# A change to a kernel

A Trainium2 kernel in raw Bass. Each change is traced through the code before it is run; then its result is given, and at the end why.

## The inputs

From the reference program:

~~~python
D_MODEL = 2048
BATCH = 1
SEQ = 256
DEPTH = 1
HEAD_DIM = 64
SWA_Q_HEADS = D_MODEL // (2 * HEAD_DIM)
SWA_KV_HEADS = max(1, SWA_Q_HEADS // 8)
SWA_GROUP = SWA_Q_HEADS // SWA_KV_HEADS
SWA_WINDOW = 128
SWA_BLOCK = 128
MOBA_HEADS = D_MODEL // (2 * HEAD_DIM)
MOBA_BLOCK = 256
MOBA_TOPK = 3
MOBA_Q_CHUNK = 32
N_HEADS = SWA_Q_HEADS + MOBA_HEADS
D_SWA = SWA_Q_HEADS * HEAD_DIM
D_SWA_KV = SWA_KV_HEADS * HEAD_DIM
D_MOBA = MOBA_HEADS * HEAD_DIM
D_MIX = D_SWA + D_MOBA
D_QKV = D_SWA + 2 * D_SWA_KV + 3 * D_MOBA
SPLIT_POINTS = [D_SWA, D_SWA + D_SWA_KV, D_SWA + 2 * D_SWA_KV,
                D_SWA + 2 * D_SWA_KV + D_MOBA, D_SWA + 2 * D_SWA_KV + 2 * D_MOBA]
REL_BUCKETS = 32
REL_MAX_DISTANCE = 2048
N_GROUPS = 4
EXPERTS_PER_GROUP = 8
N_EXPERTS = N_GROUPS * EXPERTS_PER_GROUP
D_EXPERT = 512
EXPERT_TOPK = 2
EPS = 1e-6
NEG = -1e30
SCALE = 1.0 / math.sqrt(HEAD_DIM)
kernel_name = 'hybrid_swa_sink_moba_hmoe_adaln'
_drawn_inputs = setup_inputs
def setup_inputs(seed: int = 0) -> dict:
    key = jax.random.key(seed)
    ks = jax.random.split(key, 20)
    def nrm(k, shape, scale):
        return jax.random.normal(k, shape, jnp.float32) * scale
    d = D_MODEL
    return {
        'x': nrm(ks[0], (BATCH, SEQ, d), 1.0),
        'c': nrm(ks[1], (BATCH, d), 1.0),
        'rel_bias': nrm(ks[2], (REL_BUCKETS, N_HEADS), 0.5),
        'w_ada': nrm(ks[3], (DEPTH, d, 6 * d), 0.5 * d ** -0.5),
        'b_ada': nrm(ks[4], (DEPTH, 6 * d), 0.1),
        'norm1_g': 1.0 + nrm(ks[5], (DEPTH, d), 0.02),
        'norm2_g': 1.0 + nrm(ks[6], (DEPTH, d), 0.02),
        'w_qkv': nrm(ks[7], (DEPTH, d, D_QKV), d ** -0.5),
        'attn_sinks': nrm(ks[8], (DEPTH, SWA_Q_HEADS), 0.5),
        'swa_out_g': 1.0 + nrm(ks[9], (DEPTH, D_SWA), 0.02),
        'moba_out_g': 1.0 + nrm(ks[10], (DEPTH, D_MOBA), 0.02),
        'w_o': nrm(ks[11], (DEPTH, D_MIX, d), D_MIX ** -0.5),
        'w_group': nrm(ks[12], (DEPTH, d, N_GROUPS), d ** -0.5),
        'b_group': nrm(ks[13], (DEPTH, N_GROUPS), 0.01),
        'w_expert_router': nrm(ks[14], (DEPTH, d, N_EXPERTS), d ** -0.5),
        'b_expert_router': nrm(ks[15], (DEPTH, N_EXPERTS), 0.01),
        'w_gate': nrm(ks[16], (DEPTH, N_EXPERTS, d, D_EXPERT), d ** -0.5),
        'w_up': nrm(ks[17], (DEPTH, N_EXPERTS, d, D_EXPERT), d ** -0.5),
        'w_down': nrm(ks[18], (DEPTH, N_EXPERTS, D_EXPERT, d), D_EXPERT ** -0.5),
        'final_g': 1.0 + nrm(ks[19], (d,), 0.02),
    }
def setup_inputs(seed=0):
    import zlib
    import numpy as np
    out = dict(_drawn_inputs(seed))
    spreads = {}
    factors = {'norm1_g': 6.597,
     'norm2_g': 4.979,
     'attn_sinks': 8.0,
     'swa_out_g': 8.0,
     'moba_out_g': 8.0,
     'b_group': 8.0,
     'b_expert_router': 27.238,
     'final_g': 8.372}
    for name, (base, spread) in spreads.items():
        noise = np.random.default_rng([zlib.crc32(name.encode()), seed]).standard_normal(out[name].shape)
        drawn = base * np.exp(spread * noise) if base else spread * noise
        out[name] = __import__('jax').numpy.asarray(drawn.astype(out[name].dtype))
    for name, factor in factors.items():
        out[name] = (out[name] * factor).astype(out[name].dtype)
    return out
~~~

## The kernel

This version passes the check below. Parts that the changes do not touch are left out, as marked.

~~~python
import math
from contextlib import ExitStack
import numpy as np
import concourse.bass as bass
from concourse import mybir
F32 = mybir.dt.float32
I32 = mybir.dt.int32
ALU = mybir.AluOpType
ACT = mybir.ActivationFunctionType
AX = mybir.AxisListType
P = 128
D = 2048
T = 256
H = T // P
KT = D // P
HD = 64
NHA, NHB = 16, 16
NH = NHA + NHB
KVA = 2
# ... lines 20 to 22 left out
G, EPG = 4, 8
# ... lines 24 to 27 left out
EPS = 1e-6
NEG = -1e30
LOW = -3.0e38
SCALE = 1.0 / math.sqrt(HD)
# ... lines 32 to 39 stand in the diff
EXP_CHUNKS = 6
# ... lines 41 to 51 left out
GU_END = [k + 4 for k in GU_AT]
DN_END = [k + 2 for k in DN_AT]
C_ID, C_TRI, C_ONE = 0, P, 2 * P
# ... lines 55 to 61 left out
def constants():
# ... lines 63 to 74 left out
    bad = np.zeros((NH, UL), np.float32)
    bad[:NHA, (dist < 0) | (dist >= WINDOW)] = NEG
    bad[NHA:, dist < 0] = NEG
# ... lines 78 to 108 stand in the diff
    qkv_v = w_qkv[0].rearrange("(t p) n -> p t n", p=P)
    wo_v = w_o[0].rearrange("(t p) n -> p t n", p=P)
# ... lines 111 to 115 left out
    with ExitStack() as ctx:
        def sb(name, n, dt=F32):
            return ctx.enter_context(nc.sbuf_tensor(name, [P, n], dt))
        def sem(name):
            return ctx.enter_context(nc.semaphore(name))
        ring = sb("ring", RING * SLOT)
        r12 = sb("r12", 2 * H * D + SLOTS)
        r1, r2 = r12[:, 0:H * D], r12[:, H * D:2 * H * D]
# ... lines 124 to 134 stand in the diff
        def slot(s):
            return ring[:, s * SLOT:(s + 1) * SLOT]
        x0 = r1.rearrange("p (h n) -> p h n", h=H)
# ... lines 138 to 144 stand in the diff
        hTc = r12[:, 0:KT * PAIRS].rearrange("p (k n) -> p k n", n=PAIRS)
# ... lines 146 to 161 stand in the diff
        RT0 = o
        yd = W[:, 0:D]
        EQ = W[:, 2048:2560].rearrange("p (h n) -> p h n", h=H)
# ... lines 165 to 174 left out
        ident = cst[:, C_ID:C_ID + P]
        rev = cst[:, C_REV:C_REV + P]
        tri = cst[:, C_TRI:C_TRI + P]
        ones = cst[:, C_ONE:C_ONE + P]
        iota = cst[:, C_IOTA:C_IOTA + SLOTS]
# ... lines 180 to 191 stand in the diff
        esink = small(NHA * 2).rearrange("p (h t) -> p h t", t=2)
        part = small(H * WO_CHUNKS).rearrange("p (h c) -> p h c", h=H)
        posx, gatex = (small(H * (E + 4)).rearrange("p (h e) -> p h e", h=H) for _ in range(2))
# ... lines 195 to 209 left out
        R_gm, R_v1, R_v2, R_m, R_e2, R_w1 = (rt(H) for _ in range(6))
        R_mem, R_dst = rt(H, E), rt(H, E)
        R_d1, R_d2 = rt(H), rt(H)
# ... lines 213 to 224 stand in the diff
        aff_act, aff_dve = sem("aff_act"), sem("aff_dve")
        silu_e, silu_c = sem("silu_e"), sem("silu_c")
        accd, mod_ps, mod_ok, mod_out, mod_in = sem("accd"), sem("mod_ps"), sem("mod_ok"), sem("mod_out"), sem("mod_in")
        qkv_ok = sem("qkv_ok")
        s_ps, lg_ok, nm_ok, p_ok, sum_ok = sem("s_ps"), sem("lg_ok"), sem("nm_ok"), sem("p_ok"), sem("sum_ok")
# ... lines 230 to 232 left out
        x1_ok, x1_ss, xr_ok = sem("x1_ok"), sem("x1_ss"), sem("xr_ok")
# ... lines 234 to 242 left out
        cnt_ps, cnt_ok, base_ps, base_ok, gat_ok, win_ok, pairs_in, pad_ok, shift_ok = (
            sem("cnt_ps"), sem("cnt_ok"), sem("base_ps"), sem("base_ok"), sem("gat_ok"), sem("win_ok"),
            sem("pairs_in"), sem("pad_ok"), sem("shift_ok"))
        fg_in = sem("fg_in")
        fin_in, f_ss, f_ms, f_rt, f_r, o_ok, o_out = (sem("fin_in"), sem("f_ss"), sem("f_ms"), sem("f_rt"),
# ... lines 248 to 256 stand in the diff
                n[0] += 1
# ... lines 258 to 310 stand in the diff
                    t0 = (k // 2) * (KT // 2)
                    return (slot(s).rearrange("p (t n) -> p t n", n=FE), v[e, :, t0:t0 + KT // 2, :])
# ... lines 313 to 319 stand in the diff
                dst, src = expert_chunk(4 * (m // 24) + i, k, (S0 + m) % RING)
                sp.dma_start(dst, src).then_inc(landed[(S0 + m) % RING], 16)
            def final_gain():
                sp.dma_start(fgb, bass.AP(final_g.tensor, final_g.offset, [[0, P], [1, D]])).then_inc(fg_in, 16)
# ... lines 324 to 342 left out
            sp.wait_ge(o_out, 16 * 2 * H)
        @block.gpsimd
        def _(pool):
            pool.dma_start(line, line_d).then_inc(line_in, 16)
# ... lines 347 to 360 stand in the diff
                    pool.dma_start(wr[:, :, 0:G], w_group[0].rearrange("(p t) n -> p t n", t=KT)).then_inc(rw_in, 16)
                    pool.dma_start(wr[:, :, G:NR], w_router[0].rearrange("(p t) n -> p t n", t=KT)).then_inc(rw_in, 16)
# ... lines 363 to 369 stand in the diff
                if pt_ not in (G1, G2):
                    dst = {SH2: B2, SC2: A2}[pt_]
                    pool.dma_start(dst, m_scr[pt_].rearrange("(p t) -> p t", t=KT)).then_inc(mod_in, 16)
# ... lines 373 to 393 left out
        def _(act):
# ... lines 395 to 398 left out
            for h in range(H):
                if h:
                    act.wait_ge(ss_ok, h)
                A.activation(junk, x0[:, h, :], ACT.Square, accum_out=ssum[:, h:h + 1]).then_inc(ss_ok, 1)
            act.wait_ge(ms_ok, 1)
            A.activation(rstd, rstd, ACT.Sqrt).then_inc(rt_ok, 1)
            for i in range(0, KT // 2, 2):
# ... lines 406 to 442 stand in the diff
                             accum_out=psum_[:, h, 0:1])
                last = A.activation(L[:, h % 4, T:384], L[:, h % 4, T:384], ACT.Exp, bias=nmx[:, h, 1:2],
# ... lines 445 to 448 left out
            def pt_evac(h):
# ... lines 450 to 452 left out
                A.activation(PT[:, h % 4, :], PS[:, 2 + h % 2, 0:384], ACT.Copy).then_inc(pt_ok, 1)
            def squares(b):
                act.wait_ge(y_ok, b + 1)
# ... lines 456 to 462 stand in the diff
                    exps(h)
                if 2 <= h < NH + 2:
# ... lines 465 to 472 left out
            for cc in range(WO_CHUNKS):
                act.wait_ge(x1_ok, cc + 1)
                for h in range(H):
                    last = A.activation(sq[:, h * CW:(h + 1) * CW], x1[:, h, cc * CW:(cc + 1) * CW],
                                        ACT.Square, accum_out=part[:, h, cc:cc + 1])
                last.then_inc(x1_ss, 1)
                if cc < WO_CHUNKS - 1:
# ... lines 480 to 486 stand in the diff
                    t = 2 * i + r
                    last = A.activation(h2T[:, t, :], PS[:, i % 4, r * T:(r + 1) * T], ACT.Identity,
                                        scale=A2[:, t:t + 1], bias=B2[:, t:t + 1])
                last.then_inc(tr_act, 1)
# ... lines 491 to 542 left out
        def _(dve):
# ... lines 544 to 558 left out
            for h in range(H):
                V.tensor_scalar(idr[:, h * P:(h + 1) * P], ident, rstd[:, h:h + 1], None, ALU.mult).then_inc(id_ok, 1)
            for i in range(1, KT // 2, 2):
# ... lines 562 to 614 stand in the diff
                V.tensor_tensor_reduce(out=L[:, h % 4, T:384], in0=PS[:, h % 2, T:384], in1=B[:, P:T], scale=1.0,
                                       scalar=low, op0=ALU.add, op1=ALU.max, accum_out=nmx[:, h, 1:2]).then_inc(lg_ok, 1)
                dve.wait_ge(lg_ok, h + 1)
                V.tensor_scalar(nmx[:, h, :], nmx[:, h, :], -1.0, None, ALU.mult).then_inc(nm_ok, 1)
# ... lines 619 to 642 left out
            dve.wait_ge(y_ok, NH // 2)
            for b in range(KT):
                i = b // (KT // 2)
# ... lines 646 to 662 stand in the diff
            dve.wait_ge(rt_ok, 2)
            link(V.reciprocal(rstd, rstd))
            for h in range(H):
# ... lines 666 to 680 stand in the diff
            dve.wait_ge(rt_ps, 1)
            dve.wait_ge(mod_out, 16 * 4)
# ... lines 683 to 823 left out
        def _(pe):
# ... lines 825 to 827 left out
            def transposes(rows, done_act, done_dve):
                for i in range(KT // 2):
# ... lines 830 to 833 left out
                    for r in range(2):
                        for h in range(H):
                            last = mm(PS[:, i % 4, r * T + h * P:r * T + (h + 1) * P],
# ... lines 837 to 902 stand in the diff
# ... lines 903 to 917 left out
            def square_sums(b):
                pe.wait_ge(sq_ok, b + 1)
# ... lines 920 to 926 stand in the diff
                if 2 <= h < NH + 2:
# ... lines 928 to 932 left out
            for cc in range(WO_CHUNKS):
# ... lines 934 to 936 left out
                for h in range(H):
                    for t in range(KT):
                        if cc == 0 and h == 0:
# ... lines 940 to 946 stand in the diff
            pe.wait_ge(rw_in, 64)
            for t in range(KT):
                pe.wait_ge((tr_act, tr_dve)[t // 2 % 2], KT // 4 + t // 4 + 1)
# ... lines 950 to 974 left out
# ... lines 975 to 981 stand in the diff
# ... lines 982 to 1051 left out
def kernel(**inputs):
# ... lines 1053 to 1062 left out
    for name, a in arrays.items():
        args.append(nc.dram_tensor(name, a.shape, _mybir.dt.from_np(a.dtype), kind="ExternalInput").ap())
    shape = arrays["in_x"].shape
    args.append(nc.dram_tensor("out_0", shape, _mybir.dt.float32, kind="ExternalOutput").ap())
# ... lines 1067 to 1069 left out
~~~

## The check

Each version is built for the chip and then run in the instruction-level simulator with its race detector on. The run must end, and the outputs must be finite and agree with the reference within bounds. A version can fail by a data race, a semaphore race, a deadlock, NaN or inf, wrong values, a read of memory that it has not written, or a refusal by the build. The simulator fills memory that was never written with NaN and refuses most reads of bytes that still belong to an earlier tile.

## Change 1, to the kernel above

~~~diff
--- before.py
+++ after.py
@@ -32,8 +32,12 @@
 RING = 8
 SLOT = 4096
 CW = 256
-QKV_CHUNKS = (NHA * HD + 2 * KVA * HD + 3 * NHB * HD) // CW
+QT = 4
+QC = QT * P
+COLS = [0, (NHA + 2 * KVA) * HD, (NHA + 2 * KVA + NHB) * HD, (NHA + 2 * KVA + 2 * NHB) * HD]
+QKV_CHUNKS = QT * len(COLS) + 1
 WO_CHUNKS = D // CW
+WO_STEP = 4
 ADA_CHUNKS = KT // 2
 SH1, SC1, G1, SH2, SC2, G2 = range(6)
 UL = 384
@@ -78,31 +82,47 @@
     line[:, UL:] = bad
     return c, line
 def stream_plan():
-    order = [("ada", (part, j), "pe") for part in (SH1, SC1) for j in range(ADA_CHUNKS)]
-    vec = [("adv", (part, j), "dve") for part in (G1, SH2, SC2) for j in range(ADA_CHUNKS)]
-    done = 0
-    for c in range(QKV_CHUNKS):
-        order.append(("qkv", c, "pe"))
-        upto = min(len(vec), (c + 1) * len(vec) // (QKV_CHUNKS - 2))
-        order += vec[done:upto]
-        done = upto
-    order += [("bias", 0, "bias"), ("bias", 1, "bias"), ("x", 0, "x")]
+    order = []
+    place = {"a": 0, "w": 0}
+    def add(kind, i, who, half):
+        order.append((kind, i, who, (0 if half == "a" else 4) + place[half] % 4))
+        place[half] += 1
+    late = iter([(pt_, j) for pt_ in (G1, SH2, SC2, G2) for j in range(ADA_CHUNKS)])
+    for q in range(QT + 1):
+        if q <= 1:
+            for k in range(4):
+                add("ada", (q, k), "ada", "a")
+        if q < QT:
+            for k in range(4):
+                add("qkv", (q, k), "qkv", "w")
+                if 1 <= q and k < 3:
+                    add("adv", next(late), "adv", "a")
+        if 1 <= q < QT - 1:
+            for k in range(4):
+                add("ada", (q + 1, k), "ada", "a")
+    add("qkv", (QT, 0), "qkv", "w")
+    for _ in range(2 * ADA_CHUNKS - 9):
+        add("adv", next(late), "adv", "a")
+    add("bias", 0, "bias", "w")
+    add("bias", 1, "bias", "w")
+    add("x", 0, "x", "w")
     for c in range(WO_CHUNKS):
-        order += [("wo", c, "pe"), ("adv", (G2, c), "dve")]
-    number = {(k, i): n for n, (k, i, _) in enumerate(order)}
-    seen, free = {}, []
-    for _, _, who in order:
+        add("wo", c, "pe", "w")
+        add("adv", next(late), "adv", "a")
+        add("adv", next(late), "adv", "a")
+    number, held, seen, count = {}, {}, {}, [0] * RING
+    for kind, i, who, s in order:
         seen[who] = seen.get(who, 0) + 1
-        free.append((who, seen[who]))
-    return order, number, free
+        count[s] += 32 if kind == "ada" else 16
+        number[kind, i] = (s, len(held.setdefault(s, [])) + 1, count[s])
+        held[s].append((who, seen[who]))
+    return order, number, held, count
 def layer_kernel(nc, x, c, rel_bias, w_ada, b_ada, norm1_g, norm2_g, w_qkv, attn_sinks, swa_out_g,
                  moba_out_g, w_o, w_group, b_group, w_router, b_router, w_gate, w_up, w_down,
                  final_g, cst_d, line_d, out):
-    order, number, free_at = stream_plan()
-    N0 = len(order)
-    PE0 = sum(who == "pe" for _, _, who in order)
-    assert N0 % 2 == 0
-    S0 = N0 % RING
+    order, number, held, BEFORE = stream_plan()
+    PE0 = WO_STEP * WO_CHUNKS
+    S0 = 0
     x_v = x[0].rearrange("(h p) n -> p h n", p=P)
     out_v = out[0].rearrange("(h p) n -> p h n", p=P)
     ada_v = w_ada[0].rearrange("(p t) n -> p t n", t=KT)
@@ -124,11 +144,10 @@
         r3 = sb("r3", H * D)
         W = sb("W", 7424)
         cst = sb("cst", C_N)
-        vrow = sb("vrow", P)
         gysq = sb("gysq", H * CW + 2 * T)
         gy, sq = gysq[:, 0:H * CW], gysq[:, H * CW:H * CW + 2 * T]
         idr = sb("idr", H * P)
-        sm = sb("sm", 576)
+        sm = sb("sm", 608)
         ovi = sb("ovi", 1, I32)
         base_i = sb("base_i", ROUNDS * E, I32)
         PS = ctx.enter_context(nc.psum_tensor("PS", [P, 8, 512], F32))
@@ -138,7 +157,7 @@
         qT = r1.rearrange("p (b t) -> p b t", t=T)
         hT = r2.rearrange("p (k t) -> p k t", t=T)
         yT = hT
-        kTb = r3[:, :].rearrange("p (b t) -> p b t", t=T)
+        kTb = r3[:, 0:NHB // 2 * T].rearrange("p (b t) -> p b t", t=T)
         h2T = qT
         x1 = r3[:, :].rearrange("p (h n) -> p h n", h=H)
         acc = x1
@@ -146,16 +165,18 @@
         VW = (KVA + NHB) * HD
         v_sb = W[:, 0:H * VW].rearrange("p (h n) -> p h n", h=H)
         o = H * VW
-        kTa = W[:, o:o + 2 * KVA * T].rearrange("p (b t) -> p b t", t=T)
+        kTa = W[:, o:o + KVA * T].rearrange("p (b t) -> p b t", t=T)
         o += 2 * KVA * T
         L = W[:, o:o + 4 * 384].rearrange("p (b t) -> p b t", b=4)
         PT = W[:, o + 4 * 384:o + 8 * 384].rearrange("p (b t) -> p b t", b=4)
         ada_acc = W[:, o:o + D]
+        first_acc = W[:, 6400:6400 + 2 * QC]
         mrow = W[:, o + D:o + D + 512]
         brow = W[:, o + D + 512:o + D + 1024]
         line = W[0:NH, o:o + 2 * UL]
         relb = W[0:BUCKETS, o + 2 * UL:o + 2 * UL + NH]
         u_sb = W[0:NH, o + 2 * UL + NH:o + 3 * UL + NH]
+        vrow = W[:, 2816:2944]
         g1b = W[:, 0:D]
         wr = W[:, o - 4 * T:o - 4 * T + KT * NR].rearrange("p (t n) -> p t n", n=NR)
         lgT = W[0:NR, o - 4 * T + KT * NR:o - 4 * T + KT * NR + T]
@@ -180,12 +201,12 @@
         at = [0]
         def small(n):
             at[0] += n
-            assert at[0] <= 576
+            assert at[0] <= 608
             return sm[:, at[0] - n:at[0]]
         ssum, rstd = small(H), small(H)
         cT, cE = small(KT), small(KT)
-        g1T, goT, g2T = small(KT), small(KT), small(KT)
-        g1goT = sm[:, at[0] - 3 * KT:at[0] - KT]
+        g1T, goT, bshT, bscT, g2T = small(KT), small(KT), small(KT), small(KT), small(KT)
+        cols4 = sm[:, at[0] - 5 * KT:at[0] - KT]
         A1, B1, A2, B2 = small(KT), small(KT), small(KT), small(KT)
         sink = small(NHA)
         nmx, psum_, rden = (small(NH * 2).rearrange("p (h t) -> p h t", t=2) for _ in range(3))
@@ -213,12 +234,12 @@
         FG = (S0 + EXP_CHUNKS * E - RING) % RING
         fgb, sqr = slot(FG)[:, 0:D], r12[:, 0:512]
         x_in, cst_in, small_in, line_in = sem("x_in"), sem("cst_in"), sem("small_in"), sem("line_in")
-        c_in, brow1_in, vrow_in, vec_ps, mc_ps, mc_ok = (sem(n) for n in ("c_in", "brow1_in", "vrow_in", "vec_ps", "mc_ps", "mc_ok"))
+        c_in, vrow_in, vec_ps, mc_ps, mc_ok, first_ok, qb_ps = (
+            sem(n) for n in ("c_in", "vrow_in", "vec_ps", "mc_ps", "mc_ok", "first_ok", "qb_ps"))
         landed = [sem(f"landed{s}") for s in range(RING)]
         pe_chunk = sem("pe_chunk")
         ab_ok = sem("ab_ok")
         brow_in = sem("brow_in")
-        kz = sem("kz")
         u_ps, u_ok, u_out = sem("u_ps"), sem("u_ok"), sem("u_out")
         ss_ok, ms_ok, rt_ok, id_ok = sem("ss_ok"), sem("ms_ok"), sem("rt_ok"), sem("id_ok")
         tr_ps, tr_act, tr_dve = sem("tr_ps"), sem("tr_act"), sem("tr_dve")
@@ -248,9 +269,9 @@
                                                     sem("f_r"), sem("o_ok"), sem("o_out"))
         v_ch, a_ch = sem("v_ch"), sem("a_ch")
         def on_ring(eng, kind, i):
-            n = number[kind, i]
-            eng.wait_ge(landed[n % RING], 16 * (n // RING + 1))
-            return slot(n % RING)
+            s, _, value = number[kind, i]
+            eng.wait_ge(landed[s], value)
+            return slot(s)
         def chain(eng, s):
             n = [0]
             def link(ins):
@@ -258,53 +279,65 @@
                 ins.then_inc(s, 1)
                 eng.wait_ge(s, n[0])
             return link
-        MADE = [SH1, SC1, G1, SH2, SC2, G2]
-        SUM_AFTER = {}
-        for i, pt_ in enumerate((G1, SH2, SC2)):
-            n = number["adv", (pt_, ADA_CHUNKS - 1)]
-            SUM_AFTER.setdefault(min([q for q in range(QKV_CHUNKS) if number["qkv", q] > n],
-                                     default=QKV_CHUNKS - 1), []).append(pt_)
-        NQ = NHA * HD // CW
-        BQ, BK, BV = NQ + 1, NQ + 1 + NHB * HD // CW, NQ + 1 + 2 * NHB * HD // CW
+        MADE = [G1, SH2, SC2, G2]
         CPB = CW // P
+        QB = 4 * QT
+        UNITS = [2, 1, 2, 2, 1, 2, 2, 1, 2, 1]
         block = ctx.enter_context(nc.Block())
         def quadrant_rows(pt_):
             return bass.AP(b_ada.tensor, b_ada.offset + pt_ * D, [[512, 4], [0, 32], [1, 512]])
+        def query(k, b):
+            b0 = k * NHA // 2 + b * CPB
+            return qT[:, b0:b0 + CPB, :].rearrange("p b (h t) -> p (b h) t", h=H)
+        def backwards(ps):
+            return bass.AP(ps.tensor, ps.offset + P - 1, [list(ps.ap[0]), [P, 2 * CPB], [-1, P]])
+        def value(b):
+            return v_sb[:, b // 2, P + b % 2 * 512:P + b % 2 * 512 + 512]
         @block.sync
         def _(sp):
             sp.dma_start(cT, c[0].rearrange("(p t) -> p t", t=KT)).then_inc(c_in, 16)
             sp.dma_start(cst[:, :], cst_d[:, 0:C_N]).then_inc(cst_in, 16)
-            for pt_, dst in ((SH1, brow), (SC1, sq[:, :])):
-                sp.dma_start(dst, quadrant_rows(pt_)).then_inc(brow1_in, 16)
+            sp.dma_start(x0, x_v).then_inc(x_in, 16)
             sp.dma_start(vrow[0:KT, :], norm1_g[0].rearrange("(t p) -> t p", p=P)).then_inc(vrow_in, 16)
             for i, v in enumerate((swa_out_g, moba_out_g)):
                 sp.dma_start(vrow[KT + i * KT // 2:KT + (i + 1) * KT // 2, :],
                              v[0].rearrange("(t p) -> t p", p=P)).then_inc(vrow_in, 16)
-            sp.dma_start(x0, x_v).then_inc(x_in, 16)
+            sp.dma_start(vrow[2 * KT:4 * KT, :], b_ada[0, 0:2 * D].rearrange("(t p) -> t p", p=P)).then_inc(vrow_in, 16)
             def read_by(sp, who, count):
-                s, each = {"pe": (pe_chunk, 1), "dve": (accd, 2), "bias": (lg_ok, NH // 2), "x": (xr_ok, 1)}[who]
-                sp.wait_ge(s, each * count)
-            def load(n, dst, src):
-                if n >= RING:
-                    who, count = free_at[n - RING]
-                    read_by(sp, who, count)
-                sp.dma_start(dst, src).then_inc(landed[n % RING], 16)
-            for n, (kind, i, _) in enumerate(order):
-                s = slot(n % RING)
-                if kind in ("ada", "adv"):
+                s, each = {"pe": (pe_chunk, WO_STEP), "qkv": (qb_ps, 4), "ada": (first_ok, 4), "adv": (accd, 2), "bias": (lg_ok, NH // 2),
+                           "x": (xr_ok, 1)}[who]
+                sp.wait_ge(s, QT * QB + 1 if who == "qkv" and count == QKV_CHUNKS else each * count)
+            def load(s, turn, dst, src):
+                if turn > 1:
+                    read_by(sp, *held[s][turn - 2])
+                sp.dma_start(dst, src).then_inc(landed[s], 16)
+            for kind, i, _, s in order:
+                here, turn = slot(s), number[kind, i][1]
+                if kind == "ada":
+                    q, k = i
+                    rows4 = here.rearrange("p (t a n) -> p t a n", t=4, a=2)
+                    for a in (SH1, SC1):
+                        n0 = a * D + q * QC
+                        load(s, turn if a == SH1 else 1, rows4[:, :, a], ada_v[:, 4 * k:4 * k + 4, n0:n0 + QC])
+                elif kind == "adv":
                     src = ada_v[:, 2 * i[1]:2 * i[1] + 2, i[0] * D:(i[0] + 1) * D]
-                    load(n, s.rearrange("p (t n) -> p t n", t=2), src)
+                    load(s, turn, here.rearrange("p (t n) -> p t n", t=2), src)
                 elif kind == "qkv":
-                    load(n, s.rearrange("p (t n) -> p t n", t=KT), qkv_v[:, :, i * CW:(i + 1) * CW])
+                    q, k = i
+                    if q == QT:
+                        load(s, turn, here.rearrange("p (t n) -> p t n", t=KT), qkv_v[:, :, NHA * HD:NHA * HD + CW])
+                    else:
+                        load(s, turn, here.rearrange("p (t n) -> p t n", t=QT),
+                             qkv_v[:, QT * q:QT * q + QT, COLS[k]:COLS[k] + 1024])
                 elif kind == "bias":
                     if i == 0:
                         sp.wait_ge(u_out, 16)
                     src = bass.AP(u_scr.tensor, u_scr.offset + i * 16 * UL, [[1, P], [UL, 16], [1, T]])
-                    load(n, s.rearrange("p (h k) -> p h k", h=16), src)
+                    load(s, turn, here.rearrange("p (h k) -> p h k", h=16), src)
                 elif kind == "x":
-                    load(n, s.rearrange("p (h n) -> p h n", h=H), x_v)
+                    load(s, turn, here.rearrange("p (h n) -> p h n", h=H), x_v)
                 else:
-                    load(n, s.rearrange("p (t n) -> p t n", t=KT), wo_v[:, :, i * CW:(i + 1) * CW])
+                    load(s, turn, here.rearrange("p (t n) -> p t n", t=KT), wo_v[:, :, i * CW:(i + 1) * CW])
             def expert_chunk(e, k, s):
                 if k < 4:
                     v = (gate_v, up_v)[k % 2]
@@ -313,7 +346,7 @@
                 return (slot(s).rearrange("p (t n) -> p t n", n=D), down_v[e, :, 2 * (k - 4):2 * (k - 4) + 2, :])
             for m in range(EXP_CHUNKS * E):
                 if m < RING:
-                    read_by(sp, *free_at[N0 + m - RING])
+                    read_by(sp, *held[m][-1])
                 else:
                     sp.wait_ge(pe_chunk, PE0 + m - RING + 1)
                 i, k = GROUP[m % 24]
@@ -347,14 +380,13 @@
             pool.dma_start(relb, rel_bias).then_inc(line_in, 16)
             pool.dma_start(g2T, norm2_g[0].rearrange("(p t) -> p t", t=KT)).then_inc(small_in, 16)
             pool.dma_start(sink, bass.AP(attn_sinks.tensor, attn_sinks.offset, [[0, P], [1, NHA]])).then_inc(small_in, 16)
-            nc.gpsimd.memset(r3[:, :], 0.0).then_inc(kz, 1)
             nc.gpsimd.memset(r12[:, KT * PAIRS:KT * PAIRS + SLOTS], 0.0).then_inc(pad_ok, 1)
-            nc.gpsimd.memset(W[:, H * VW:H * VW + 2 * KVA * T], 0.0).then_inc(kz, 1)
             pool.wait_ge(u_ok, 1)
             pool.dma_start(u_scr, u_sb).then_inc(u_out, 16)
-            for i, pt_ in enumerate(MADE[2:]):
-                pool.wait_ge(mod_ok, i + 2 if i else 1)
-                if pt_ == G2:
+            for i, pt_ in enumerate(MADE):
+                if i:
+                    pool.wait_ge(mod_ok, i)
+                if pt_ == SC2:
                     pool.wait_ge(y_ok, NH // 2)
                     pool.dma_start(g1b, bass.AP(m_scr.tensor, m_scr.offset + G1 * D, [[0, P], [1, D]])).then_inc(mod_in, 16)
                     pool.dma_start(iota_pairs, cst_d[:, C_N:C_N + PAIRS]).then_inc(pairs_in, 16)
@@ -363,7 +395,7 @@
                     pool.dma_start(rb[:, 0:G], bass.AP(b_group.tensor, b_group.offset, [[0, P], [1, G]])).then_inc(rw_in, 16)
                     pool.dma_start(rb[:, G:NR], bass.AP(b_router.tensor, b_router.offset, [[0, P], [1, E]])).then_inc(rw_in, 16)
                 pool.dma_start(brow, quadrant_rows(pt_)).then_inc(brow_in, 16)
-                pool.wait_ge(mod_ok, i + 3)
+                pool.wait_ge(mod_ok, i + 1)
                 rows = bass.AP(mrow.tensor, mrow.offset, [[mrow.ap[0][0] * 32, 4], [1, 512]])
                 pool.dma_start(m_scr[pt_].rearrange("(q n) -> q n", q=4), rows).then_inc(mod_out, 16)
                 pool.wait_ge(mod_out, 16 * (i + 1))
@@ -406,37 +438,37 @@
                 act.wait_ge(tr_ps, i + 1)
                 A.activation(hT[:, 2 * i:2 * i + 2, :], PS[:, i % 4, :].rearrange("p (k t) -> p k t", k=2),
                              ACT.Copy).then_inc(tr_act, 1)
-            act.wait_ge(ab_ok, 1)
-            act.wait_ge(tr_act, KT // 4)
-            act.wait_ge(tr_dve, KT // 4)
-            for t in range(0, KT, 2):
-                A.activation(hT[:, t, :], hT[:, t, :], ACT.Identity, scale=A1[:, t:t + 1],
-                             bias=B1[:, t:t + 1]).then_inc(aff_act, 1)
-            for cc in range(QKV_CHUNKS):
-                act.wait_ge(pe_chunk, 2 * ADA_CHUNKS + cc + 1)
-                ps = PS[:, cc % 4, :]
-                ps2 = ps.rearrange("p (b t) -> p b t", b=2)
-                if cc < NQ or BQ <= cc < BK:
-                    b0 = cc * CPB if cc < NQ else NHA // 2 + (cc - BQ) * CPB
-                    back = bass.AP(ps.tensor, ps.offset + P - 1, [list(ps.ap[0]), [P, 2 * CPB], [-1, P]])
-                    A.activation(qT[:, b0:b0 + CPB, :].rearrange("p b (h t) -> p (b h) t", h=H), back, ACT.Copy,
-                                 scale=SCALE).then_inc(qkv_ok, 1)
-                elif cc == NQ:
-                    act.wait_ge(kz, 2)
-                    for g in range(KVA):
-                        for r in range(2):
-                            A.activation(kTa[64 * r:64 * r + 64, 2 * g + r, :], ps[64 * g:64 * g + 64, 0:T], ACT.Copy)
-                    A.activation(v_sb[:, :, 0:P], ps[:, T:2 * T].rearrange("p (h n) -> p h n", h=H),
-                                 ACT.Copy).then_inc(qkv_ok, 1)
-                elif cc < BV:
-                    b0 = (cc - BK) * CPB
-                    for r in range(2):
-                        dst = kTb[64 * r:64 * r + 64, 2 * b0 + r:2 * b0 + r + 3:2, :]
-                        last = A.activation(dst, ps2[64 * r:64 * r + 64], ACT.Copy)
-                    last.then_inc(qkv_ok, 1)
-                else:
-                    n0 = P + (cc - BV) * CW
-                    A.activation(v_sb[:, :, n0:n0 + CW], ps2, ACT.Copy).then_inc(qkv_ok, 1)
+            def affine(q):
+                act.wait_ge(ab_ok, q + 1)
+                if q == 0:
+                    act.wait_ge(tr_act, KT // 4)
+                    act.wait_ge(tr_dve, KT // 4)
+                for t in (QT * q, QT * q + 2):
+                    A.activation(hT[:, t, :], hT[:, t, :], ACT.Identity, scale=A1[:, t:t + 1],
+                                 bias=B1[:, t:t + 1]).then_inc(aff_act, 1)
+            affine(0)
+            for k in range(4):
+                if k == 3:
+                    affine(1)
+                for b in range(4):
+                    n = 4 * k + b
+                    act.wait_ge(qb_ps, n + 1)
+                    ps = PS[:, n % 4, :]
+                    if k < 2:
+                        A.activation(query(k, b), backwards(ps), ACT.Copy, scale=SCALE).then_inc(qkv_ok, 1)
+                    elif k == 2:
+                        A.activation(kTb[:, 2 * b:2 * b + 2, :], ps.rearrange("p (b t) -> p b t", b=2),
+                                     ACT.Copy).then_inc(qkv_ok, 1)
+                    else:
+                        A.activation(value(b), ps, ACT.Copy).then_inc(qkv_ok, 1)
+            affine(2)
+            affine(3)
+            act.wait_ge(qb_ps, QT * QB + 1)
+            ps = PS[:, 0, :]
+            for g in range(KVA):
+                for r in range(2):
+                    A.activation(kTa[64 * r:64 * r + 64, g, :], ps[64 * g:64 * g + 64, 0:T], ACT.Copy)
+            A.activation(v_sb[:, :, 0:P], ps[:, T:2 * T].rearrange("p (h n) -> p h n", h=H), ACT.Copy).then_inc(qkv_ok, 1)
             def exps(h):
                 act.wait_ge(nm_ok, h + 1)
                 A.activation(L[:, h % 4, 0:T], L[:, h % 4, 0:T], ACT.Exp, bias=nmx[:, h, 0:1],
@@ -456,7 +488,7 @@
                 if b >= 2:
                     act.wait_ge(yss_ps, b - 1)
                 A.activation(sq[:, b % 2 * T:(b % 2 + 1) * T], yT[:, b, :], ACT.Square).then_inc(sq_ok, 1)
-            act.wait_ge(mod_out, 16 * 3)
+            act.wait_ge(mod_out, 16 * 2)
             act.wait_ge(small_in, 32)
             for h in range(NH + 4):
                 if h < NH:
@@ -480,7 +512,7 @@
                     act.wait_ge(x1_ss, cc + 1)
             act.wait_ge(ms_ok, 2)
             A.activation(rstd, rstd, ACT.Sqrt).then_inc(rt_ok, 1)
-            act.wait_ge(ab_ok, 2)
+            act.wait_ge(ab_ok, QT + 1)
             for i in range(0, KT // 2, 2):
                 act.wait_ge(tr_ps, KT // 2 + i + 1)
                 for r in range(2):
@@ -562,53 +594,96 @@
                 dve.wait_ge(tr_ps, i + 1)
                 V.tensor_copy(hT[:, 2 * i:2 * i + 2, :], PS[:, i % 4, :].rearrange("p (k t) -> p k t", k=2)).then_inc(tr_dve, 1)
             def mod_row(i):
-                dve.wait_ge(*((brow1_in, 32) if i < 2 else (brow_in, 16 * (i - 1))))
-                if i > 2:
-                    dve.wait_ge(mod_out, 16 * (i - 2))
-                V.tensor_tensor(mrow, PS[:, 6, :], sq[:, :] if i == 1 else brow, ALU.add).then_inc(mod_ok, 1)
+                dve.wait_ge(mod_ps, i + 1)
+                dve.wait_ge(brow_in, 16 * (i + 1))
+                if i:
+                    dve.wait_ge(mod_out, 16 * i)
+                V.tensor_tensor(mrow, PS[:, 6, :], brow, ALU.add).then_inc(mod_ok, 1)
             dve.wait_ge(vec_ps, 1)
-            V.tensor_copy(g1goT, PS[:, 5, 0:2 * KT])
-            for i in range(2):
-                dve.wait_ge(pe_chunk, ADA_CHUNKS * (i + 1))
-                mod_row(i)
-                dve.wait_ge(mc_ps, i + 1)
-                cols = PS[:, 7, :].rearrange("p (j q r) -> p q j r", j=4, q=4)[:, :, :, 0]
-                V.tensor_copy((B1, A1)[i].rearrange("p (q j) -> p q j", q=4), cols).then_inc(mc_ok, 1)
-            dve.wait_ge(mc_ok, 2)
-            V.scalar_tensor_tensor(A1, A1, 1.0, g1T, ALU.add, ALU.mult).then_inc(ab_ok, 1)
-            dve.wait_ge(ab_ok, 1)
-            dve.wait_ge(tr_act, KT // 4)
-            dve.wait_ge(tr_dve, KT // 4)
-            for t in range(1, KT, 2):
-                V.tensor_scalar(hT[:, t, :], hT[:, t, :], A1[:, t:t + 1], B1[:, t:t + 1], ALU.mult, ALU.add).then_inc(aff_dve, 1)
-            ada_n = [0]
-            def ada_chunk(pt_, j):
-                w = on_ring(dve, "adv", (pt_, j)).rearrange("p (t n) -> p t n", t=2)
-                for r in range(2):
-                    t = 2 * j + r
-                    if t == 0:
-                        if pt_ != G1:
-                            dve.wait_ge(mod_ps, MADE.index(pt_) - 2)
-                        ins = V.tensor_scalar(ada_acc, w[:, 0, :], cT[:, 0:1], None, ALU.mult)
-                    else:
-                        dve.wait_ge(accd, ada_n[0])
-                        ins = V.scalar_tensor_tensor(ada_acc, w[:, r, :], cT[:, t:t + 1], ada_acc, ALU.mult, ALU.add)
-                    ins.then_inc(accd, 1)
-                    ada_n[0] += 1
+            link(V.tensor_copy(cols4, PS[:, 5, 0:4 * KT]))
+            link(V.tensor_scalar_add(bscT, bscT, 1.0))
+            first_n, ada_n = [0], [0]
+            def first_row(q, t):
+                w = on_ring(dve, "ada", (q, t // 4)).rearrange("p (t n) -> p t n", t=4)[:, t % 4]
+                if t == 0:
+                    if q:
+                        dve.wait_ge(mc_ps, q)
+                    ins = V.tensor_scalar(first_acc, w, cT[:, 0:1], None, ALU.mult)
+                else:
+                    dve.wait_ge(first_ok, first_n[0])
+                    ins = V.scalar_tensor_tensor(first_acc, w, cT[:, t:t + 1], first_acc, ALU.mult, ALU.add)
+                ins.then_inc(first_ok, 1)
+                first_n[0] += 1
+            def shift_scale(q):
+                ts = slice(QT * q, QT * q + QT)
+                dve.wait_ge(mc_ps, q + 1)
+                V.tensor_tensor(B1[:, ts], PS[:, 4, 0:QT], bshT[:, ts], ALU.add).then_inc(mc_ok, 1)
+                V.tensor_tensor(A1[:, ts], PS[:, 4, QT:2 * QT], bscT[:, ts], ALU.add).then_inc(mc_ok, 1)
+                dve.wait_ge(mc_ok, 2 * q + 2)
+                V.tensor_tensor(A1[:, ts], A1[:, ts], g1T[:, ts], ALU.mult).then_inc(ab_ok, 1)
+                dve.wait_ge(ab_ok, q + 1)
+                if q == 0:
+                    dve.wait_ge(tr_act, KT // 4)
+                    dve.wait_ge(tr_dve, KT // 4)
+                for t in (QT * q + 1, QT * q + 3):
+                    V.tensor_scalar(hT[:, t, :], hT[:, t, :], A1[:, t:t + 1], B1[:, t:t + 1], ALU.mult,
+                                    ALU.add).then_inc(aff_dve, 1)
+            def ada_row(pt_, t):
+                w = on_ring(dve, "adv", (pt_, t // 2)).rearrange("p (t n) -> p t n", t=2)[:, t % 2]
+                if t == 0:
+                    if pt_ != G1:
+                        dve.wait_ge(mod_ps, MADE.index(pt_))
+                    ins = V.tensor_scalar(ada_acc, w, cT[:, 0:1], None, ALU.mult)
+                else:
+                    dve.wait_ge(accd, ada_n[0])
+                    ins = V.scalar_tensor_tensor(ada_acc, w, cT[:, t:t + 1], ada_acc, ALU.mult, ALU.add)
+                ins.then_inc(accd, 1)
+                ada_n[0] += 1
+            def add_part(q, n):
+                k, b = n // 4, n % 4
+                dve.wait_ge(qb_ps, QB * q + n + 1)
+                ps = PS[:, n % 4, :]
+                if k < 2:
+                    V.scalar_tensor_tensor(query(k, b), backwards(ps), SCALE, query(k, b), ALU.mult,
+                                           ALU.add).then_inc(qkv_ok, 1)
+                elif k == 2:
+                    at_ = kTb[:, 2 * b:2 * b + 2, :]
+                    V.tensor_tensor(at_, ps.rearrange("p (b t) -> p b t", b=2), at_, ALU.add).then_inc(qkv_ok, 1)
+                else:
+                    V.tensor_tensor(value(b), ps, value(b), ALU.add).then_inc(qkv_ok, 1)
+            early = iter([(pt_, t) for pt_ in (G1, SH2) for t in range(KT)])
+            for t in range(KT):
+                first_row(0, t)
+            shift_scale(0)
             dve.wait_ge(u_out, 16)
-            for i, pt_ in enumerate((G1, SH2, SC2)):
-                for j in range(ADA_CHUNKS):
-                    ada_chunk(pt_, j)
-                dve.wait_ge(mod_ps, i + 1)
-                mod_row(2 + i)
+            for q in range(QT):
+                if q:
+                    dve.wait_ge(qkv_ok, QB * q)
+                t = 0
+                for n in range(QB):
+                    if q:
+                        add_part(q, n)
+                    if q < QT - 1:
+                        if n < len(UNITS):
+                            for _ in range(UNITS[n]):
+                                first_row(q + 1, t)
+                                t += 1
+                        elif ada_n[0] < KT:
+                            ada_row(*next(early))
+                        if n == 12:
+                            shift_scale(q + 1)
+                    elif n:
+                        if n == 1:
+                            mod_row(0)
+                        for _ in range(2 if n == 1 else 1):
+                            ada_row(*next(early))
+            assert next(early, None) is None
+            mod_row(1)
             def logits(h):
                 dve.wait_ge(s_ps, h + 1)
-                if h % 16 == 0:
-                    n = number["bias", h // 16]
-                    dve.wait_ge(landed[n % RING], 16 * (n // RING + 1))
                 if h >= 4:
                     dve.wait_ge(pt_ps, h - 3)
-                B = slot(number["bias", h // 16] % RING).rearrange("p (h k) -> p h k", h=16)[:, h % 16, :]
+                B = on_ring(dve, "bias", h // 16).rearrange("p (h k) -> p h k", h=16)[:, h % 16, :]
                 low = sink[:, h:h + 1] if h < NHA else LOW
                 V.tensor_tensor_reduce(out=L[:, h % 4, 0:T], in0=PS[:, h % 2, 0:T], in1=B, scale=1.0, scalar=low,
                                        op0=ALU.add, op1=ALU.max, accum_out=nmx[:, h, 0:1])
@@ -646,17 +721,21 @@
                 V.scalar_tensor_tensor(yT[:, b, :], yT[:, b, :], goT[:, b:b + 1], sq[:, i * T:(i + 1) * T],
                                        ALU.mult, ALU.mult).then_inc(yn_ok, 1)
             gyv = gy[:, :].rearrange("p (h n) -> p h n", h=H)
+            rows = iter([(pt_, t) for pt_ in (SC2, G2) for t in range(KT)])
             for cc in range(WO_CHUNKS):
-                dve.wait_ge(pe_chunk, 2 * ADA_CHUNKS + QKV_CHUNKS + cc + 1)
+                dve.wait_ge(pe_chunk, WO_STEP * (cc + 1))
                 if cc == 0:
                     dve.wait_ge(xr_ok, 1)
-                    dve.wait_ge(mod_in, 16 * 3)
+                    dve.wait_ge(mod_in, 16 * 2)
                 cols = slice(cc * CW, (cc + 1) * CW)
                 gb = g1b[:, cols].unsqueeze(1).to_broadcast([P, H, CW])
                 link(V.tensor_tensor(gyv, PS[:, cc % 4, :].rearrange("p (h n) -> p h n", h=H), gb, ALU.mult))
                 ins = V.tensor_tensor(x1[:, :, cols], x1[:, :, cols], gyv, ALU.add)
                 ins.then_inc(x1_ok, 1)
-                ada_chunk(G2, cc)
+                for i in range(4):
+                    ada_row(*next(rows))
+                if cc == 4:
+                    mod_row(2)
             dve.wait_ge(x1_ss, WO_CHUNKS)
             link(V.reduce_sum(ssum, part, axis=AX.X))
             V.tensor_scalar(rstd, ssum, 1.0 / D, EPS, ALU.mult, ALU.add).then_inc(ms_ok, 1)
@@ -666,15 +745,14 @@
                 V.tensor_scalar(idr[:, h * P:(h + 1) * P], ident, rstd[:, h:h + 1], None, ALU.mult).then_inc(id_ok, 1)
             dve.wait_ge(mod_in, 16 * 3)
             V.scalar_tensor_tensor(A2, A2, 1.0, g2T, ALU.add, ALU.mult).then_inc(ab_ok, 1)
-            dve.wait_ge(ab_ok, 2)
+            dve.wait_ge(ab_ok, QT + 1)
             for i in range(1, KT // 2, 2):
                 dve.wait_ge(tr_ps, KT // 2 + i + 1)
                 for t in (2 * i, 2 * i + 1):
                     last = V.tensor_scalar(h2T[:, t, :], PS[:, i % 4, t % 2 * T:(t % 2 + 1) * T], A2[:, t:t + 1],
                                            B2[:, t:t + 1], ALU.mult, ALU.add)
                 last.then_inc(tr_dve, 1)
-            dve.wait_ge(mod_ps, 4)
-            mod_row(5)
+            mod_row(3)
             link(V.memset(posx[:, :, E:E + 4], -1.0))
             link(V.memset(gatex[:, :, E:E + 4], 0.0))
             dve.wait_ge(rw_in, 64)
@@ -837,66 +915,73 @@
                                       rows(h, 2 * i + r), idr[:, h * P:(h + 1) * P],
                                       start=True, stop=True)
                     last.then_inc(tr_ps, 1)
-            pe.wait_ge(vrow_in, 48)
+            pe.wait_ge(vrow_in, 64)
             pe.wait_ge(cst_in, 16)
-            mm(PS[:, 5, 0:2 * KT], vrow[0:2 * KT, :], ident[0:2 * KT, 0:2 * KT], start=True, stop=True).then_inc(vec_ps, 1)
+            mm(PS[:, 5, 0:4 * KT], vrow[0:4 * KT, :], ident[0:4 * KT, 0:4 * KT], start=True, stop=True).then_inc(vec_ps, 1)
             pe.wait_ge(id_ok, H)
             pe.wait_ge(x_in, 16)
             transposes(lambda h, t: x0[:, h, t * P:(t + 1) * P], lambda i: (i + 2) // 2, lambda i: (i + 1) // 2)
-            pe.wait_ge(silu_c, 1)
-            with pe.Fori(0, 2) as i:
-                for j in range(ADA_CHUNKS):
-                    pe.wait_ge(landed[j], 16 * i + 16)
-                    w = slot(j).rearrange("p (t n) -> p t n", t=2)
-                    for r in range(2):
-                        for q in range(4):
-                            last = mm(PS[32 * q:32 * q + 32, 6, :], cT[:, 2 * j + r:2 * j + r + 1].to_broadcast([P, 32]),
-                                      w[:, r, 512 * q:512 * q + 512], start=(j + r == 0), stop=(j + r == ADA_CHUNKS))
-                    last.then_inc(pe_chunk, 1)
-                pe.wait_ge(mod_ok, i + 1)
-                for j in range(4):
-                    last = nc.tensor.transpose(PS[:, 7, j * P:(j + 1) * P], mrow[:, j * P:(j + 1) * P], ident)
-                last.then_inc(mc_ps, 1)
             def sum_part(i):
                 pe.wait_ge(accd, 2 * ADA_CHUNKS * (i + 1))
-                pe.wait_ge(mod_ok, 2 + i)
+                if i:
+                    pe.wait_ge(mod_ok, i)
                 for q in range(4):
                     last = mm(PS[32 * q:32 * q + 32, 6, :], ones[:, 0:32], ada_acc[:, 512 * q:512 * q + 512],
                               start=True, stop=True)
                 last.then_inc(mod_ps, 1)
-            n_sum = 0
-            for cc in range(QKV_CHUNKS):
-                w = on_ring(pe, "qkv", cc).rearrange("p (t n) -> p t n", t=KT)
-                if cc >= 4:
-                    pe.wait_ge(qkv_ok, cc - 3)
-                ps = PS[:, cc % 4, :]
-                for sub in range(2):
-                    if cc < BV and not (cc == NQ and sub == 1):
-                        for t in range(KT):
-                            if cc == 0 and sub == 0:
-                                pe.wait_ge((aff_act, aff_dve)[t % 2], t // 2 + 1)
-                            last = mm(ps[:, sub * T:(sub + 1) * T], w[:, t, sub * P:(sub + 1) * P], hT[:, t, :],
-                                      start=(t == 0), stop=(t == KT - 1))
-                    elif cc == NQ:
-                        for h in range(H):
-                            for t in range(KT):
-                                last = mm(ps[:, T + h * P:T + (h + 1) * P], hT[:, t, h * P:(h + 1) * P], w[:, t, P:2 * P],
-                                          start=(t == 0), stop=(t == KT - 1))
-                    else:
-                        for t in range(KT):
-                            last = mm(ps[:, sub * CW:(sub + 1) * CW], hT[:, t, sub * P:(sub + 1) * P], w[:, t, :],
-                                      start=(t == 0), stop=(t == KT - 1))
-                last.then_inc(pe_chunk, 1)
-                for _ in SUM_AFTER.get(cc, ()):
-                    sum_part(n_sum)
-                    n_sum += 1
-            pe.wait_ge(qkv_ok, QKV_CHUNKS)
+            def column_sums(q):
+                pe.wait_ge(first_ok, KT * (q + 1))
+                if q:
+                    pe.wait_ge(mc_ok, 2 * q)
+                for j in range(2 * QT):
+                    last = mm(PS[:, 4, j:j + 1], first_acc[:, j * P:(j + 1) * P], ones[:, 0:1], start=True, stop=True)
+                last.then_inc(mc_ps, 1)
+            pe.wait_ge(tr_act, KT // 4)
+            pe.wait_ge(tr_dve, KT // 4)
+            column_sums(0)
+            for q in range(QT):
+                pe.wait_ge(aff_act, 2 * q + 2)
+                pe.wait_ge(aff_dve, 2 * q + 2)
+                for k in range(4):
+                    w = on_ring(pe, "qkv", (q, k)).rearrange("p (t n) -> p t n", t=QT)
+                    if k == 3 and q < QT - 1:
+                        column_sums(q + 1)
+                    for b in range(4):
+                        n = QB * q + 4 * k + b
+                        if n >= 4:
+                            pe.wait_ge(qkv_ok, n - 3)
+                        ps = PS[:, n % 4, :]
+                        if k < 3:
+                            for sub in range(2):
+                                for t in range(QT):
+                                    last = mm(ps[:, sub * T:(sub + 1) * T], w[:, t, (2 * b + sub) * P:(2 * b + sub + 1) * P],
+                                              hT[:, QT * q + t, :], start=(t == 0), stop=(t == QT - 1))
+                        else:
+                            h, n0 = b // 2, b % 2 * 512
+                            for t in range(QT):
+                                last = mm(ps, hT[:, QT * q + t, h * P:(h + 1) * P], w[:, t, n0:n0 + 512],
+                                          start=(t == 0), stop=(t == QT - 1))
+                        last.then_inc(qb_ps, 1)
+                if q == QT - 2:
+                    sum_part(0)
+            w = on_ring(pe, "qkv", (QT, 0)).rearrange("p (t n) -> p t n", t=KT)
+            pe.wait_ge(qkv_ok, QT * QB - 3)
+            for t in range(KT):
+                mm(PS[:, 0, 0:T], w[:, t, 0:P], hT[:, t, :], start=(t == 0), stop=(t == KT - 1))
+            for h in range(H):
+                for t in range(KT):
+                    last = mm(PS[:, 0, T + h * P:T + (h + 1) * P], hT[:, t, h * P:(h + 1) * P], w[:, t, P:2 * P],
+                              start=(t == 0), stop=(t == KT - 1))
+            last.then_inc(qb_ps, 1)
+            sum_part(1)
+            pe.wait_ge(qkv_ok, QT * QB + 1)
             def scores(h):
                 if h >= 2:
                     pe.wait_ge(lg_ok, h - 1)
-                k = kTa[:, 2 * (h // (NHA // KVA)) + h % 2, :] if h < NHA else kTb[:, h - NHA, :]
-                mm(PS[:, h % 2, 0:T], qT[:, h // 2, P:T], k, start=True, stop=True)
-                mm(PS[:, h % 2, T:384], qT[:, h // 2, 0:P], k[:, 0:P], start=True, stop=True).then_inc(s_ps, 1)
+                r = slice(64 * (h % 2), 64 * (h % 2) + 64)
+                k = kTa[r, h // (NHA // KVA), :] if h < NHA else kTb[r, (h - NHA) // 2, :]
+                mm(PS[:, h % 2, 0:T], qT[r, h // 2, P:T], k, start=True, stop=True)
+                mm(PS[:, h % 2, T:384], qT[r, h // 2, 0:P], k[:, 0:P], start=True, stop=True).then_inc(s_ps, 1)
             def transpose_p(h):
                 pe.wait_ge(pn_ok, h + 1)
                 if h >= 2:
@@ -920,7 +1005,7 @@
                 i, n = divmod(b, KT // 2)
                 mm(PS[:, 6 + i, 0:T], ones, sq[:, b % 2 * T:(b % 2 + 1) * T], start=(n == 0),
                    stop=(n == KT // 2 - 1)).then_inc(yss_ps, 1)
-            pe.wait_ge(mod_ok, 5)
+            pe.wait_ge(mod_ok, 2)
             for h in range(NH + 5):
                 if h < NH:
                     scores(h)
@@ -940,7 +1025,9 @@
                             pe.wait_ge(yn_ok, t + 1)
                         last = mm(PS[:, cc % 4, h * CW:(h + 1) * CW], yT[:, t, h * P:(h + 1) * P], w[:, t, :],
                                   start=(t == 0), stop=(t == KT - 1))
-                last.then_inc(pe_chunk, 1)
+                last.then_inc(pe_chunk, WO_STEP)
+                if cc == 5:
+                    sum_part(2)
             pe.wait_ge(id_ok, 2 * H)
             pe.wait_ge(x1_ok, WO_CHUNKS)
             transposes(lambda h, t: x1[:, h, t::KT], lambda i: KT // 4 + (i + 2) // 2, lambda i: KT // 4 + (i + 1) // 2)
@@ -975,7 +1062,7 @@
             pe.wait_ge(hg_dve, KT // 2)
             def chunk_at(g, m):
                 s = (S0 + m) % RING
-                pe.wait_ge(landed[s], 16 * (N0 // RING + 1 + (S0 + m) // RING) + 48 * g)
+                pe.wait_ge(landed[s], BEFORE[s] + 16 * (1 + (S0 + m) // RING) + 48 * g)
                 return s
             def scatter(p):
                 pe.wait_ge(selT_ok, p + 1)
~~~

### Trace

1. Hunks in order.
 - Constants and `stream_plan`: ring split into slots 0-3 ("a") and 4-7 ("w"); `number` now holds (slot, turn, landed value).
 - Layout: `vrow` in `W[2816:2944]`, `first_acc` in `W[6400:7424]`, `kTb` and `kTa` halved, `sm` 608, `cols4`.
 - Semaphores: `first_ok`, `qb_ps` added; `kz`, `brow1_in` gone.
 - SP: loads by slot and turn. Pool: zeroing memsets removed, `MADE` of four parts.
 - ACT: affine by quarter, evacuation of the first quarter. DVE: `first_row`, `shift_scale`, `add_part`, `ada_row`.
 - PE: column sums in bank 4, QKV in four K-quarters through banks 0-3, scores on 64 rows; `sum_part(2)` after `cc == 5`; expert waits from `BEFORE`.

2. Ring slots. The "a" half carries 16 `ada` and 32 `adv` loads: ada(0) 0-3, ada(1) 0-3, adv 0,1,2, ada(2) 3,0,1,2, adv 3,0,1, ada(3) 2,3,0,1, adv 2,3,0, then 7 and 16 more. The total is 48, so slots come out even. The "w" half has 17+2+1+8=28: qkv(4,0) in slot 4, bias in 5 and 6, x in 7, wo0 in 4. `late` yields 9+7+16=32, exactly the supply.

3. Can a landed wait be met early? An `ada` load is two DMAs, and `count[s] += 32` makes the waited value include both. The next load on the slot waits `held[s][turn - 2]`; the second DMA passes turn 1 but follows that wait in the same SP stream. Rates match: 4 `first_ok` per ada chunk, 2 `accd` per adv, 4 `qb_ps` per qkv, and 65 for the seventeenth. The Trainium skill warns that only the full count means landed; the full count is what is waited for.

4. Experts. `S0 = 0`, and `chunk_at` waits `BEFORE[s] + 16*(1 + m//8) + 48g`: one load per eight chunks, three per 24. `PE0 = 32` equals eight wo increments of 4, and `read_by` for "pe" multiplies by `WO_STEP`. The counts agree. The increment of 4 departs from the skill's general remark of 1 for compute semaphores; that is a residual build question, with nothing printed that refuses it.

5. Values of shift and scale. A slot is 4096 = 4 rows of 1024, SH1's 512 then SC1's. `first_acc` columns j=0..3 are shift tiles 4q+j, j=4..7 scale tiles. The matmul against `ones[:, 0:1]` sums over partitions into `PS[:, 4, j]`, so `B1[:, ts]` takes columns 0:4 and `A1` 4:8. Biases: `vrow` rows 32-63 hold `b_ada[0, 0:2*D]`, and `cols4` spans g1T, goT, bshT, bscT in allocation order. `vrow_in` reaches 64 through four DMAs. `bscT` gets 1.0 after a linked copy. Correct.

6. Is `cT` finished when `first_row` reads it, with PE's `silu_c` wait gone? The producing lines are left out. If the final write is on DVE, as the e/c pair suggests, `link(V.tensor_copy(cols4, ...))` waits for a later instruction on that in-order engine. This stays a small unseen risk.

7. `W` overlaps. o starts at 2304; `kTa` is 2304-2816, `vrow` 2816-2944, `ada_acc` 3328-5376, `mrow` 5376-5888, `brow` 5888-6400, `first_acc` 6400-7424. `ada_acc` covers `line` and `u_sb`, but DVE waits `u_out` before its first `ada_row`. `mrow` and `brow` lie in PT; ACT waits `mod_out` 32 before attention, after `mod_row(1)` read `brow`. Pool reloads `brow` for SC2 only after `y_ok` 16. L overwrites `ada_acc` only after `mod_row(1)` waited `mod_ps` 2. `sm` grows by 32 while a 128-wide tensor goes.

8. First-quarter order. DVE's 16 `first_row(0)` set `first_ok` 16; PE sums and sets `mc_ps` 1; DVE makes A1, B1, waits `mc_ok` 2, `ab_ok` 1. Even tiles go to ACT, odd to DVE; PE waits 2q+2 on both. `column_sums(q)` reuses bank 4 after `mc_ok` 2q, and `first_row(q, 0)` overwrites after `mc_ps` q.

9. Can quarter 0 hang? PE before block 12 waits `first_ok` 32. DVE's `UNITS` sum to 16 in n=0..9 without waiting on PE blocks. At n=10,11,12 three `ada_row` need adv0 and adv1; adv1 sits behind qkv(1,1), which needs `qb_ps` 8, already met. `shift_scale(1)` follows `mc_ps` 2. ACT has evacuated 12 blocks before `affine(1)`, so PE's block 15 wait of 12 holds. No cycle.

10. Middle and last quarters. For q=1, DVE waits `qkv_ok` 16, then `add_part` n waits `qb_ps` 17+n; PE runs four blocks ahead. ada(3) needs `accd` 8, 10, 12, given by 6+6 rows. In q=2 rows 12-15 finish at n=13, so `sum_part(0)` gets `accd` 16. In q=3, row 18 needs adv9 behind qkv(4,0), which waits `qb_ps` 52; block 51 needs only `qkv_ok` 48. Sixteen SH2 rows run: two at n=1, fourteen after. It proceeds.

11. `qkv_ok` has two producers. ACT gives 1-16, DVE starts only after 16, and ACT's last follows `qb_ps` 65, which PE reaches after `qkv_ok` 61. PE then needs all 65. Each wait has one set of increments that meets it.

12. Is removed zeroing still needed? `scores` now takes `r = slice(64 * (h % 2), ...)` in both operands, so the other half is never read. Even heads use row half 0 and bank 0, odd heads half 64 and bank 1, so the skill's prohibition on different row tiles in one bank at once is respected. `kTa` r-halves are both written for each g.

13. Addresses: `COLS` is 0, 1280, 2304, 3328; `query` starts at k*8+2b; `value(b)` covers both 512 halves for each token half. DVE adds take one PSUM input only. `query` overwrites x0 after its transposes were evacuated.

14. Output projection. SC2's 16 rows are cc=0..3. At cc=4 the G2 row 0 waits `mod_ps` 3, given after PE's cc=5. Does cc=5 depend on DVE's cc=4? wo5 follows adv24 and adv25, needing `accd` 42 and 44, reached at the end of cc=2; bank 1's earlier result was consumed at cc=1. So `sum_part(2)` gets `accd` 48, and `mod_row(2)` follows. Bank 6 was released by the finished `yn_ok` work. `mod_in` 32 covers B2 and g1b; A2's increment needs `mod_ok` 3. `ab_ok` 5 is four quarters plus A2. The final `sum_part(3)` call is in left-out lines; its waits become `accd` 64, `mod_ok` 3, consistent.

15. Weighing: no printed fault was found. The riskiest new access is the DVE accumulation into `qT`, `kTb` and `v_sb` started by ACT, closed by `dve.wait_ge(qkv_ok, QB * q)`. Remaining doubt lies in left-out users of `cT` and `number`, and the increment of 4. The forecast is that the version passes.

Verdict before the run: it passes the check (chance of passing: 80 in 100).

### Result

The version passed the check. It also gave the right result on a Trainium2 chip.

## Why change 1 passed

A near version failed with a data race:

~~~text
RaceCondition: Single-core race (core 0)
READ(sm) without proper synchronization with prior op WRITE(sm) which is DVE instruction #542, but this READ is only synchronized with DVE instructions through #541.
Prior Instruction I-2711 : DVE TensorScalarPtr wait:S[mod_in]>=48 out=[dt.float32@sm_set+148:[[608, 128], [1, 16]]] in=[dt.float32@sm_set+148:[[608, 128], [1, 16]], 1, dt.float32@sm_set+100:[[608, 128], [1, 16]]] op0=AluOpType.add reverse0=False op1=AluOpType.mult reverse1=False apply_transpose=False is_tensor_scalar_addr=False is_scalar_tensor_tensor=True is_tensor_tensor_scan=False negate_second_output=False  update:S[ab_ok]++1
[cut]
~~~

From that version to this one:

~~~diff
--- before.py
+++ after.py
@@ -513,5 +513,5 @@
             act.wait_ge(ms_ok, 2)
             A.activation(rstd, rstd, ACT.Sqrt).then_inc(rt_ok, 1)
-            act.wait_ge(ab_ok, 2)
+            act.wait_ge(ab_ok, QT + 1)
             for i in range(0, KT // 2, 2):
                 act.wait_ge(tr_ps, KT // 2 + i + 1)
@@ -746,5 +746,5 @@
             dve.wait_ge(mod_in, 16 * 3)
             V.scalar_tensor_tensor(A2, A2, 1.0, g2T, ALU.add, ALU.mult).then_inc(ab_ok, 1)
-            dve.wait_ge(ab_ok, 2)
+            dve.wait_ge(ab_ok, QT + 1)
             for i in range(1, KT // 2, 2):
                 dve.wait_ge(tr_ps, KT // 2 + i + 1)
~~~

`ab_ok` used to be raised once for A1 and once for A2, so `ab_ok, 2` meant that A2 was complete. Now `shift_scale(q)` raises it once per quarter, four times before attention, and A2's `scalar_tensor_tensor` gives the fifth. The wait has to be `ab_ok, QT + 1`, which is 5, and it stands on ACT before `scale=A2[:, t:t + 1]` and on DVE before its `h2T` tiles.

The near version kept 2 in both places, already met after `shift_scale(1)`. Its message names the prior write as the instruction with `wait:S[mod_in]>=48`, output at sm offset 148 and `update:S[ab_ok]++1`. Adding up `small` gives A2 at 148 and g2T at 100, so this is the A2 line. The read was synchronized only through DVE #541, one short of #542. The reader's engine is cut off; likely it is one of the two `h2T` loops. `tr_ps` does not help: the first of those transposes depend on `id_ok` and `x1_ok`, not on A2.

The rule comes from the code's counts and the message. The Trainium skill's VectorE page adds that program order alone does not make a same-engine read-after-write safe. The near version's effect on a chip is not run.

The trace in hindsight. The forecast was right. Step 14 decided it with "`ab_ok` 5 is four quarters plus A2", the count the near version lacks. It did not test what a leftover 2 would admit, nor name the two `h2T` loops that read A2. The riskiest access chosen in step 15, the accumulation behind `qkv_ok`, is sound but is not where the near version broke.

Recounted: 48 and 28 ring loads, `accd` 42, 44 and 48, and 65 for both `qb_ps` and `qkv_ok`.

Step 6 (`cT`) guessed at left-out lines, and step 14's `sum_part(3)` call rested on them. The pass settles both for the checker, and settles that the build takes the increment of 4; the chip run gave the right result.

To carry over. When a change splits one signalled step into several on a shared semaphore, recount every later wait on it, including a wait on the producing engine itself, because an old threshold can be met before the write it used to guard.
